# Two-layer transformer trunk with attention, gated convolutional feed-forward and layer norms

A Trainium2 kernel in Tile, and a series of changes to it. Each change is traced through the code, then its result is given.

Weights stream from DRAM as halves of `[P, HW]` into `raw` tiles of `wpool` (seven slots), are split into a high and a low part, and feed TensorE matmuls that accumulate in PSUM tiles of tags `acc` and `at` (four slots each). Parts of the down, value and output projections use a seven-product scheme over quads: `four_sums` forms the sums of a pair of activation blocks, `sum_weights` forms the weight sums in the DRAM tiles `tsum`, and `quad_halves` fixes the order in which `("w", ...)` and `("t", ...)` halves are used. For the down projection the sums of pairs go to `xT` (early), to token columns of `st` and `up` that are no longer needed (`direct`), or to `late_sums`, which takes the `gb0` and `gb1` slots between `early_sums` and the norm vectors. Side work is registered with `at(n, ...)` for a step counted from the present one. The order in which the code issues reads and writes becomes the dependency order, and slots are handed on when the earlier tile's last use is done.

## The inputs

The reference program's inputs, by name, type and shape:

~~~text
x: float32 [1, 256, 2048]
rel_bias: float32 [32, 16]
moba_w_qkv: float32 [1, 2048, 6144]
moba_w_o: float32 [1, 2048, 2048]
swa_w_kv: float32 [2048, 1024]
swa_w_q: float32 [1, 2048, 2048]
swa_sinks: float32 [1, 16]
swa_w_o: float32 [1, 2048, 2048]
ffn_w_up: float32 [2, 2048, 11008]
ffn_conv_w: float32 [2, 3, 11008]
ffn_conv_b: float32 [2, 11008]
ffn_w_down: float32 [2, 5504, 2048]
ln_g: float32 [2, 2, 2048]
ln_b: float32 [2, 2, 2048]
~~~

## The kernel

This version passes the check below. Parts that the changes do not touch are left out, as marked.

~~~python
import math
from contextlib import ExitStack
from itertools import cycle
import numpy as np
import concourse.bass as bass
import concourse.tile as tile
from concourse import mybir
from concourse.masks import make_identity
from concourse._compat import with_exitstack
F32 = mybir.dt.float32
F32R = mybir.dt.float32r
AF = mybir.ActivationFunctionType
ALU = mybir.AluOpType
AX = mybir.AxisListType
P = 128
T = 256
D = 2048
KB = D // P
NH = 16
KVH = 4
GRP = NH // KVH
DFF = 5504
FT = DFF // P
NCH = D // 512
NBUCKET = 32
MAXD = 128
SWA = 128
ALPHA = math.sqrt(2.0)
EPS = 1e-5
NEG = -1e30
SCALE = P ** -0.5
UL = 384
RAW_FIRST = 5
RAW_BUFS = 7
DMA_SCRATCH = 4096
HALF_BUFS = 4
AHEAD = HALF_BUFS - 1
HW = 1024
SHIFT = 8
PAD = 64
LINE = 8
SPARE = 4
WARM = 18
MEASURE = ((36, 38), (4, 3))
ENDING = 4
COLS = 2 * (((0, 4), (4, 8), (8, 12), (12, 16)),)
WINDOW_BLOCKS = 2 * (HALF_BUFS + SPARE)
WINDOW = WINDOW_BLOCKS // 2
OPENING = 4
TURNS = 12
TWO_ORDER = [(k, c) for k in range(12) for c in range(2)] + [(k, c) for c in range(2) for k in range(12, KB)]
QUADS = ((14, 12, 6, 6), (14, 12, 6, 0))
LEAD = ((4, 1), (4, 1))
TRAIL = (11, 4)
WO_LEAD = [(k, c) for c in range(2) for k in range(8, 12)] + [(k, 0) for k in range(12, 14)]
WO_MID = [(14, 0), (15, 0)]
WO_LAST = [(k, 1) for k in range(12, 16)]
S_EARLY = 8
S_DIRECT = 2
S_HELD = 2
SUM_AT = {3: 0, 1: 1, 2: 2, 4: 3}
TWO_QUADS = ((0, 1, 2, 4, 5, 6, 3), (5, 4, 0, 1, 2, 3))
SUMS_AHEAD = (0, 1)
SUMS_AT = {8: 0, 9: 1, 10: 2, 11: 3, 12: 4, 13: 5}
QUAD_LIST = [(l, n, j) for l in range(2) for n in range(4) for j in range(QUADS[l][n] // 2)]
DOWN_QUADS = [[q for q in QUAD_LIST if q[0] == l and q[1] < 2] for l in range(2)]
WO_QUADS = [[(l, 2, j) for j in range(QUADS[l][2] // 2)] for l in range(2)]
def quad_halves(l, n):
    if n >= 2:
        return wo_halves(QUADS[l][n])
    q = QUADS[l][n]
    plain = [(k, c) for c in range(2) for k in range(2 * q, FT)]
    two = lambda *b: ("w", *b, *(plain.pop(0) for _ in range(2 - len(b))))
    order = [two() for _ in range(LEAD[l][n])]
    tight = max(q - (len(plain) - (n * (WINDOW_BLOCKS + 2 * TRAIL[l]) or 6)) // 2, 0)
    for i, j in enumerate(j for j in TWO_QUADS[n] if 2 * j < q):
        for x in range(2):
            a, b = (4 * j + 2 * x, 0), (4 * j + 2 * x + 1, 0)
            sums = [("t", j, 2 * x), ("t", j, 2 * x + 1)]
            if i < tight - (0 if x else q // 2):
                order += [sums[0], two(a, b), sums[1]]
            else:
                order += [sums[0], two(a), sums[1], two(b)]
        order.append(two((4 * j + 1, 1), (4 * j + 3, 1)))
    return order + [two() for _ in range(len(plain) // 2)]
def wo_halves(q):
    halves = lambda bs: [("w", *bs[i:i + 2]) for i in range(0, len(bs), 2)]
    if q == 6:
        order = halves([(2 * p + 1, c) for c in range(2) for p in range(q)] + [(12, 0), (13, 0)])
        for i, j in enumerate((2, 0, 1)):
            t = [("t", j, x) for x in range(4)]
            order += t[:2] + halves([(4 * j, 0), (4 * j + 2, 0)]) + t[2:] + (halves(WO_MID) if i == 0 else [])
# ... lines 93 to 97 left out
    order = halves(WO_LEAD)
    sums, others = [("t", j, i) for j in range(len(q) // 2) for i in range(4)], halves(mid)
    while sums:
        order += [sums.pop(0)] + others[:1]
        others = others[1:]
    return order + others + halves(WO_LAST)
def raw_halves(l, n):
    return [h[1:] for h in quad_halves(l, n) if h[0] == "w"]
@with_exitstack
def trunk(ctx: ExitStack, tc: tile.TileContext, wst, wq, xT_in, x_in, relb, umask, sinks, conv_in, ln_g, ln_b, out):
    nc = tc.nc
    ctx.enter_context(tc.manual_schedule())
    const = ctx.enter_context(tc.tile_pool(name="const", bufs=1))
    stat = ctx.enter_context(tc.tile_pool(name="stat", bufs=4))
    big = ctx.enter_context(tc.tile_pool(name="big", bufs=1))
    wpool = ctx.enter_context(tc.tile_pool(name="wpool", bufs=RAW_BUFS))
    spool = ctx.enter_context(tc.tile_pool(name="spool", bufs=HALF_BUFS))
    psum = ctx.enter_context(tc.tile_pool(name="psum", bufs=4, space=bass.MemoryType.PSUM))
    dram = ctx.enter_context(tc.tile_pool(name="dram", bufs=1, space=bass.MemoryType.DRAM))
    gbp = ctx.enter_context(tc.tile_pool(name="gbp", bufs=1))
    tsum = {q: dram.tile([4, P, HW], F32, name=f"t{i}") for i, q in enumerate(QUAD_LIST)}
    source, used = [], iter(range(wst.shape[0]))
    def next_halves(width, shift=0):
        return [(wst[next(used)], shift) for _ in range(width * D // (P * HW))]
    def next_quads(l, n):
        return [(tsum[l, n, h[1]][h[2]] if h[0] == "t" else wst[next(used)], 0) for h in quad_halves(l, n)]
    for l, width in enumerate((D, KVH * P)):
        if QUADS[l][3]:
            source += next_halves(D // 2) + next_halves(D, SHIFT) + next_quads(l, 3) + next_halves(D, SHIFT)
        else:
            source += next_halves(width) + next_halves((2 * D, KVH * P + D)[l], SHIFT)
        source += next_quads(l, 2) + next_halves(D // 2) if QUADS[l][2] else next_halves(D)
        source += next_halves(2 * DFF, SHIFT) + next_quads(l, 0) + next_quads(l, 1)
    source, shifts = zip(*source)
    n_halves = len(source)
    raws, halves, aside = {}, {}, {}
    todo = {"load": 0, "high": 0, "low": 0}
    reach, placed = {}, {}
    def pieces(u):
        return (slice(0, HW // 2), slice(HW // 2, HW)) if u < RAW_FIRST else (slice(0, HW),)
    def load_weights(behind=None):
        u = todo["load"]
        if u < n_halves:
            raws[u] = wpool.tile([P, HW], F32, name="raw")
# ... lines 142 to 146 left out
    def home(tile, j):
        return [tile[:, k:k + 2, :].rearrange("p a b -> p (a b)") for k in (4 * j, 4 * j + 2)]
    def high_upto(i, behind=None):
        while todo["high"] <= min(i, n_halves - 1):
# ... lines 151 to 153 left out
            else:
                wh = spool.tile([P, HW], F32R, name="wh")
                wl = spool.tile([P, HW + PAD], F32R, name="wl")[:, shifts[s]:shifts[s] + HW]
# ... lines 157 to 164 left out
    def low_piece(s, c):
        wh, wl = placed[s]
        nc.vector.tensor_tensor(out=wl[:, c], in0=raws[s][:, c], in1=wh[:, c].bitcast(F32), op=ALU.subtract)
# ... lines 168 to 179 left out
    def at(n, f, *a, first=False):
        fs = before.setdefault(slot["now"] + n, [])
        fs.insert(0 if first else len(fs), (f, a))
    def soon(n, f, *a):
        ahead_of_splits.setdefault(slot["now"] + n, []).append((f, a))
    def pe_at(n, f, *a):
        behind.setdefault(slot["now"] + n, []).append((f, a))
    def run(agenda):
        for n in sorted(n for n in agenda if n <= slot["now"]):
            for f, a in agenda.pop(n):
                f(*a)
    def step():
        run(behind)
        slot["now"] += 1
# ... lines 194 to 207 left out
    big.tile([P, LINE], F32, name="gap")
    xT = big.tile([P, KB, 2 * T], F32R, name="xT")
    res = big.tile([P, 2, D], F32, name="res")
    st = big.tile([P, NH, 2 * T], F32R, name="st")
    def load_input():
        xc = res.rearrange("p t (a c) -> p (t a) c", c=T)
        def load_x(k, n=2, queue=nc.sync):
            queue.dma_start(xc[:, k:k + n], xT_in[:, k:k + n, :])
        def split_x(k, n=2):
            ks = slice(k, k + n)
            nc.scalar.activation(xT[:, ks, 0:T], xc[:, ks], AF.Copy)
            nc.vector.tensor_tensor(out=xT[:, ks, T:2 * T], in0=xc[:, ks], in1=xT[:, ks, 0:T].bitcast(F32),
                                    op=ALU.subtract)
# ... lines 221 to 237 left out
    def load_residual(t):
        nc.sync.dma_start(res[:, t, :], x_in[t * P:(t + 1) * P, :])
    for t in range(2):
        at(84 + 6 * t, load_residual, t)
    ident = const.tile([P, P], F32, name="ident")
    make_identity(nc, ident)
    warm = psum.tile([P, 512], F32, name="at")
    for _ in range(WARM):
        nc.tensor.transpose(warm[:, 0:P], ident, ident)
    few = const.tile([P, 56], F32, name="few")
# ... lines 248 to 253 left out
    sk = const.tile([P, NH], F32, name="sk")
    nsk = const.tile([P, NH], F32, name="nsk")
    def load_sinks():
        nc.sync.dma_start(sk, bass.AP(tensor=sinks.tensor, offset=sinks.offset, ap=[[0, P], [1, NH]]))
    at(98, load_sinks)
    def sum_weights(q, i):
        w, t = wq[QUAD_LIST.index(q)], tsum[q]
        def add(o, a):
            nc.gpsimd.dma_start(o, a, accum_op=ALU.add, max_dma_last_dim=8 * HW)
# ... lines 263 to 266 left out
        else:
            add(t[i - 4], t[(0, 2)[i - 6]])
    def plan_sums(quads, n0, period):
        for j, q in enumerate(quads):
            for i, m in ((0, 0), (1, 2), (4, 4), (2, 5), (5, 6), (3, 8), (6, 9), (7, 13)):
                at(n0 + int(j * period + m), sum_weights, q, i)
    def sums_at_end(q):
        for n, i in enumerate((0, 1, 4, 2, 5, 3, 6, 7)):
            at(1 + n, sum_weights, q, i)
    def load_bias(bias, l, h0, h1):
        (nc.gpsimd if l else nc.sync).dma_start(bias[:, h0:h1, :], relb[:, h0:h1, :])
    def mask_bias(bias, mask, h0, h1):
        b = bias[:, h0:h1, :]
        nc.vector.scalar_tensor_tensor(b, b, 1 / SCALE, mask.to_broadcast([P, h1 - h0, 2 * P]), op0=ALU.mult, op1=ALU.add)
    def cols(w, j):
        return w[:, j * P:(j + 1) * P]
    def ws_unit(acc):
        o = acc[:, 0:T]
        def high(wh, k, j, stop=False):
            nc.tensor.matmul(acc, cols(wh, j), xT[:, k, :], start=(k == 0), stop=stop)
        def low(wl, k, j):
            nc.tensor.matmul(o, cols(wl, j), xT[:, k, 0:T], start=False, stop=False)
# ... lines 289 to 303 left out
        def row(n, first):
            o, moving = (acc[:, 0:T], slice(0, T)) if n else (acc, slice(0, 2 * T))
            for k in range(KB):
                nc.tensor.matmul(o, cols(pair[k // 8][n], k % 8), xT[:, k, moving], start=(first and k == 0),
                                 stop=(not first and k == KB - 1), skip_group_check=True)
# ... lines 309 to 319 left out
        def high(u, t, ks):
            part = lambda a: a.rearrange("p (s t c) -> p s t c", s=2, t=2)[:, :, t, :]
            for k in ks:
                nc.tensor.matmul(part(accs[u]), cols(pair[u][k // 8][0], k % 8), part(xT[:, k, :]),
                                 start=(t == 0 and k == 0), stop=False)
# ... lines 325 to 340 left out
        def __init__(self, src, nk):
            self.src, self.nk, self.half, self.pos = src, nk, None, 0
        def block(self, ahead=AHEAD):
            if self.pos % 2 == 0:
                self.half = take(ahead)
            j = self.pos % 2
            self.pos += 1
            return [w[:, j * 512:(j + 1) * 512] for w in self.half]
# ... lines 349 to 390 left out
    def acc_tile():
        return psum.tile([P, 512], F32, name="acc")
    def minus(out, a, b):
        nc.vector.tensor_tensor(out=out, in0=a, in1=b, op=ALU.subtract)
    def by_block(a):
        return a.rearrange("p (a b) -> p a b", b=P)
    def four_sums(f, out):
        nc.vector.tensor_tensor(out=by_block(out[:, 0:T]), in0=by_block(f[:, 0, :]), in1=f[:, :, P:T], op=ALU.subtract)
        s = lambda i: out[:, i * P:(i + 1) * P]
        minus(s(2), s(1), f[:, 0, 0:P])
        nc.vector.tensor_tensor(out=s(3), in0=f[:, 1, 0:P], in1=s(2), op=ALU.add)
    def pair_sums(y, f, sm, a, b):
        def whole():
            z = y.bitcast(F32)
            nc.vector.tensor_tensor(out=f, in0=z[:, :, 0:T], in1=z[:, :, T:2 * T], op=ALU.add)
        def combine():
            four_sums(f, sm)
        return whole, combine, lambda: split_four(sm, a, b)
    def split_four(sm, a, b):
        nc.scalar.activation(a, by_block(sm), AF.Copy)
        minus(b, by_block(sm), a.bitcast(F32))
    def scale_shift():
        return [gbp.tile([P, D], F32, name=f"gb{i}") for i in range(2)]
    def two_chunks(l, which, n, src, quad_sums, fold, measure, at_end, scratch, at_half={}):
# ... lines 415 to 441 left out
        def bank(key):
            if key not in banks:
                banks[key] = acc_tile() if isinstance(key, tuple) else psum.tile([P, 512], F32, name="at")
            return banks[key]
# ... lines 446 to 454 left out
        def evac(n, t, acc):
            fold(n, t, acc)
            if measure:
                measure(n, t)
        def combine_banks(o, a, b, op):
            nc.vector.tensor_tensor(out=o, in0=a, in1=b, op=op)
# ... lines 461 to 464 left out
        for hx, ps in enumerate(steps):
# ... lines 466 to 477 left out
            if ready and hx == max(first_end, quads_end):
# ... lines 479 to 481 left out
                for t in range(2):
                    if measure and at_end:
                        at(MEASURE[l][0] + t if which == 0 else 4, measure, n, t)
            if not ready and hx == quads_end:
                chain(close)
            if not ready and hx == first_end:
                for t in range(2):
                    at(0 if close else max(9 - (first_end - quads_end), t), evac, n, t, banks[0, t])
        return [banks[1, t] for t in range(2)]
    def project_out(src, nk, li, homes, preload, turnover=None, paired=None, early_sums=None, wo_sums=None, src_pair=None, direct=None, held=()):
# ... lines 492 to 494 left out
        if paired is not None:
            n_here = sum(len(quad_halves(l, n)) for n in range(2))
        elif QUADS[l][2]:
            n_here = len(quad_halves(l, 2)) + nk
        w0 = nexth["i"] + n_here - WINDOW
        n0 = w0 + WINDOW
        after = homes is not None
        aside.update({w0 + j: (xT, j) for j in range(SPARE)})
        def settle():
            ring, h = homes()
            aside.update({w0 - len(ring) + j: x for j, x in enumerate(ring) if x})
            aside.update({w0 + SPARE + j: h[j] for j in range(4)})
            aside.update({n0 + 4: h[4], n0 + 5: h[5], n0 + 6: h[0], n0 + 7: h[1]})
            first = w0 - len(ring) - AHEAD
            for i in range(first, w0 + 3):
                reach[i] = i + min(AHEAD + (i - first) * 3 // 5, len(ring) - 1)
            for i, s in enumerate((4, 6, 7, 9, 11, 12, 13), w0 - 4):
                reach[i] = min(max(reach[i], w0 + s), n0 + 5)
        stats = stat.tile([P, 2, NCH + 1, 6], F32, name="stats", bufs=1, padded_shape=[P, 2, NCH + 1, 8])
        opened = set()
        def load_gb():
            for i, a in enumerate((ln_g, ln_b)):
                nc.gpsimd.dma_start(gb[i], bass.AP(tensor=a.tensor, offset=a.offset + li * D, ap=[[0, P], [1, D]]))
        def load_gb_piece(n, i):
            a, c = (ln_g, ln_b)[i], slice(n * 512, (n + 1) * 512)
            nc.sync.dma_start(gb[i][:, c], bass.AP(tensor=a.tensor, offset=a.offset + li * D + n * 512,
                                                   ap=[[0, P], [1, 512]]))
        def add(out, a, b):
            nc.vector.tensor_tensor(out=out, in0=a, in1=b, op=ALU.add)
        ag, rs = {}, {}
        if not after:
            ms = stat.tile([P, 6], F32R, name="ms", bufs=1)
            parts = stat.tile([P, 6, 12], F32R, name="parts", bufs=1)
            as_rows = dram.tile([6, (NCH - 1) * 512], F32, name="rows")
# ... lines 529 to 536 left out
        def measure(n, t):
            nc.vector.bn_stats(stats[:, t, n, :], res[:, t, n * 512:(n + 1) * 512])
        def evac(n, t, acc):
            fold(n, t, acc)
            measure(n, t)
        def sums(p):
            return pair_sums(src_pair(p), paired[:, 0:2 * T].rearrange("p (a b) -> p a b", b=T),
                             paired[:, 2 * T:2 * T + 512], *quad_sums(p))
        def split_sums(p):
            a, b = (xT[:, 2 * p + i:2 * p + 4:2, :] for i in range(2))
            f = early_sums[p // 4][:, p % 4 * 512:(p % 4 + 2) * 512].rearrange("p (a b) -> p a b", b=512)
            nc.scalar.activation(a, f, AF.Copy)
            minus(b, f, a.bitcast(F32))
        def quad_sums(p):
            if wo_sums:
                return wo_sums(p)
            if p < S_EARLY:
                return by_block(xT[:, 2 * p, :]), by_block(xT[:, 2 * p + 1, :])
            if p < first_late:
                return direct(p)
            s, o = late_sums[(p - first_late) // 2], (p - first_late) % 2 * 1024
            return by_block(s[:, o:o + 512]), by_block(s[:, o + 512:o + 1024])
        def both_chunks(n, which, scratch, at_half={}):
            return two_chunks(l, which, n, src, quad_sums, fold, measure, after or not n, scratch, at_half)
        def moments(t):
            ag[t] = next(ring["ag"])
            nc.vector.bn_aggr(ag[t], stats[:, t, 0:NCH if after or not t else NCH + 1, :])
            sd = next(ring["sd"])
            nc.scalar.activation(sd, ag[t][:, 1:2], AF.Sqrt, bias=eps, scale=1.0)
            if t and after:
                nc.scalar.activation(junk, eps, preload)
            rs[t] = next(ring["rs"])
            return sd
        def norm(t, c):
            cs = slice(c[0] * P, c[1] * P)
            z = res[:, t, cs]
            nc.vector.scalar_tensor_tensor(z, z, ag[t][:, 0:1], gb[0][:, cs], op0=ALU.subtract, op1=ALU.mult)
            nc.vector.scalar_tensor_tensor(z, z, rs[t], gb[1][:, cs], op0=ALU.mult, op1=ALU.add)
            if not after:
                nc.sync.dma_start(out[t * P:(t + 1) * P, cs], z)
        def row_parts():
            sg = few[:, 0:24].rearrange("p (i c) -> p i c", i=2)
            for i, a in enumerate((ln_g, ln_b)):
                nc.gpsimd.dma_start(sg[:, i, :], bass.AP(tensor=a.tensor, offset=a.offset + li * D,
                                                         ap=[[12, P], [1, 12]]))
# ... lines 582 to 589 left out
        def rows():
            nc.gpsimd.dma_start(paired[0:6, 0:(NCH - 1) * 512], as_rows)
            for c, w in ((0, 1024), (1024, 512)):
                rank.append(wpool.tile([P, HW], F32R, name="raw")[0:6, 0:w])
                nc.scalar.activation(rank[-1], paired[0:6, c:c + w], AF.Copy)
        def scaled(n):
            z = res[:, 1, n * 512:(n + 1) * 512]
            nc.vector.tensor_tensor(out=z, in0=z, in1=gb[0][:, n * 512:(n + 1) * 512], op=ALU.mult)
        def last_piece(i):
            z = res[:, 1, (NCH - 1) * 512:]
# ... lines 600 to 604 left out
        def centre(half):
            z = slice(D - 512 + half * 256, D - 256 + half * 256)
            nc.vector.scalar_tensor_tensor(res[:, 1, z], res[:, 1, z], ag[1][:, 0:1], gb[0][:, z],
                                           op0=ALU.subtract, op1=ALU.mult)
        def split_third():
            z = res[:, 1, 2 * 512:3 * 512]
            hl = wpool.tile([P, HW], F32R, name="raw")
            one = wpool.tile([P, HW], F32R, name="raw")[:, 0:P]
# ... lines 613 to 616 left out
        def finish(sd):
            part = lambda n, c=slice(0, 512): res[:, 1, n * 512:(n + 1) * 512][:, c]
            halves_of = (slice(0, 256), slice(256, 512))
            def store(n, c=slice(0, 512)):
                nc.sync.dma_start(out[P:2 * P, n * 512:(n + 1) * 512][:, c], part(n, c))
            def last_chunk(c):
                z = part(NCH - 1, c)
                nc.vector.scalar_tensor_tensor(z, z, rs[1], gb[1][:, D - 512:][:, c], op0=ALU.mult, op1=ALU.add)
                store(NCH - 1, c)
            mean = ag[1][:, 0:1]
            nc.gpsimd.tensor_copy(ms[:, 0:2], mean.to_broadcast([P, 2]))
            nc.gpsimd.tensor_tensor(out=ms[:, 2:3], in0=mean, in1=ms[:, 0:1].bitcast(F32), op=ALU.subtract)
            nc.scalar.activation(ms[:, 3:5], sd.to_broadcast([P, 2]), AF.Copy)
            sums = [psum.tile([P, 512], F32, name="at") for n in range(NCH - 1)]
            for n in range(2):
                nc.tensor.matmul(sums[n], ident, part(n), start=True, stop=False)
            for i in range(2):
                nc.tensor.matmul(sums[2], third[0], third[1 + i], start=(i == 0), stop=False)
            centre(0)
            nc.vector.reciprocal(rs[1], sd)
            minus(ms[:, 5:6], sd, ms[:, 3:4].bitcast(F32))
            pt = psum.tile([P, 512], F32, name="at")
            nc.tensor.transpose(pt[0:6, 0:P], ms.bitcast(F32), ident)
            msT = wpool.tile([P, HW], F32R, name="raw")[0:6, 0:P]
            nc.scalar.activation(msT, pt[0:6, 0:P], AF.Copy)
            for n in range(NCH - 1):
                nc.tensor.matmul(sums[n], msT, rank[n // 2][:, n % 2 * 512:n % 2 * 512 + 512], start=False, stop=True)
            last_chunk(halves_of[0])
            nc.scalar.activation(part(0), sums[0], AF.Copy, scale=rs[1])
            centre(1)
            last_chunk(halves_of[1])
            store(0)
            nc.scalar.activation(part(2), sums[2], AF.Copy, scale=rs[1])
            for c in halves_of:
                nc.vector.tensor_scalar(part(1, c), sums[1][:, c], rs[1], None, op0=ALU.mult)
                store(1, c)
            store(2)
        def turn(t, c):
            k0, k1 = c
            w = (k1 - k0) * P
            pt = psum.tile([P, 512], F32, name="at")
# ... lines 658 to 662 left out
        def low(t, c, pt):
            ks = slice(*c)
            nc.vector.tensor_tensor(out=xT[:, ks, T + t * P:T + (t + 1) * P], in0=pt,
                                    in1=xT[:, ks, t * P:(t + 1) * P].bitcast(F32), op=ALU.subtract)
        def late(t, i):
            last = i == WINDOW - 1
            if t == 0 and not after and i == WINDOW // 2:
                for s in range(2):
                    measure(NCH - 2, s)
                for n in range(NCH - 1):
                    scaled(n)
                split_third()
            if t == 0 and last:
                evac(NCH - 1, 0, accs[0])
                sd = moments(0)
# ... lines 678 to 680 left out
                if not after:
                    rows()
            if t == 1 and after:
                first = 3 if paired is None else 4
                if first <= i < first + 4:
                    c = COLS[0][i - first]
                    low(0, c, turn(0, c))
                if 5 <= i < 7:
                    high_upto(n0 + i + 1)
            if t == 1 and last:
                if after:
                    evac(NCH - 1, 1, accs[1])
                else:
                    last_piece(1)
                sd = moments(1)
                if after:
                    nc.vector.reciprocal(rs[1], sd)
                else:
                    finish(sd)
        if paired is not None:
            first_late = S_EARLY + S_DIRECT
            late_sums = [gbp.tile([P, D], F32R, name=f"gb{1 - i}") for i in range((QUADS[l][0] - first_late + 1) // 2)]
            gb = scale_shift()
            both = quad_halves(l, 0) + quad_halves(l, 1)
            last_of = lambda p0, p1=FT: max(i for i, h in enumerate(both) if h[0] == "w" and
                                            any(p0 <= k // 2 < min(p1, QUADS[l][i >= len(quad_halves(l, 0))])
                                                for k, _ in h[1:]))
            quads_end = last_of(0)
            for n in range(NCH):
                if after:
                    at(last_of(0) + 1 + 2 * n, load_gb_piece, n, 1)
                    at(last_of(first_late + 2) + 5 + 4 * n, load_gb_piece, n, 0)
                else:
                    for i in range(2):
                        at(quads_end - 4 + 2 * n + i, load_gb_piece, n, i)
            for i, p in ((1, 0), (2, 4), (3, 6), (6, 2)):
                at(i, split_sums, p)
            for i, sm in enumerate(held):
                at(4 + i, split_four, sm, *quad_sums(first_late + i))
            for p in range(first_late + len(held), QUADS[l][0]):
                for i, f in enumerate(sums(p)):
                    at(S_EARLY + 3 + 6 * (p - first_late - len(held)) + i, f)
            accs = both_chunks(0, 0, lambda: paired)
            for t in range(2):
                at(0, fold, 1, t, accs[t])
                at(MEASURE[l][1] + 3 * t, measure, 1, t)
            if after:
                settle()
            if not after:
                at(40, row_parts)
            accs = both_chunks(2, 1, lambda: paired)
            nc.scalar.activation(junk, eps, AF.Sqrt)
            if not after:
                accs.append(acc_tile())
            else:
                sums_at_end(WO_QUADS[1][0])
            mv.tilewise(accs, nk - WINDOW_BLOCKS, WINDOW_BLOCKS, late, None if after else lambda: last_piece(0))
            return lambda c: norm(1, c), (lambda c: turn(1, c), lambda c, pt: low(1, c, pt))
        gb = scale_shift()
        if QUADS[l][2]:
            quads_end = max(i for i, h in enumerate(quad_halves(l, 2)) if h[0] == "t" or h[1][0] < 2 * QUADS[l][2])
            for i in range(2 * NCH):
                at(quads_end + AHEAD + 1 + i, load_gb_piece, i // 2, i % 2)
            accs = both_chunks(0, 2, lambda: turnover.work.rearrange("p a b -> p (a b)"), {16: (turnover, settle)})
            for t in range(2):
                at(4, evac, 1, t, accs[t])
        else:
            load_gb()
        for n in range(2 if QUADS[l][2] else 0, NCH):
            accs = [acc_tile(), acc_tile()]
            if n == 1 and turnover:
                turnover()
            if n == 1 and after:
                settle()
            if n < NCH - 1:
# ... lines 756 to 758 left out
            else:
                nc.scalar.activation(junk, eps, AF.Sqrt)
                sums_at_end(DOWN_QUADS[l][SUMS_AHEAD[l]])
                mv.chunk(accs, late=late)
        return lambda c: norm(1, c), (lambda c: turn(1, c), lambda c, pt: low(1, c, pt))
    def closing(l, h):
        return h == NH - 1 or (l == 0 and h == NH // 2 - 1)
    def attention(pool, l, h, q, vt, k, bias, oT, pair):
        at_tile = lambda: psum.tile([P, 512], F32, name="at")
# ... lines 768 to 770 left out
        S = {}
        tiles = ((0, slice(0, P)), (1, slice(P, 3 * P)))
        def three(o, a, b, stop=True):
            for i, j in ((0, 0), (1, 0), (0, 1)):
                nc.tensor.matmul(o, a[i], b[j], start=(i == j), stop=(stop and j == 1))
        def scores():
            S["ps"] = ps = at_tile()
            nc.tensor.matmul(ps[:, 0:P], qT[:, 0:P], kT[:, 0:P], start=True, stop=True)
            three(ps[:, P:3 * P], (qs[:, 0, :], qs[:, 1, :]), (ks[:, 0, :], ks[:, 1, :]))
        def logits():
            S["L"] = L = pool.tile([P, 3 * P], F32, name="L", bufs=2)
            for t, c in tiles:
                nc.vector.tensor_tensor_reduce(L[:, c], S["ps"][:, c], bias[:, h, (1 - t) * P:2 * P], -SCALE,
                                               nsk[:, h:h + 1] if l else -NEG, ALU.add, ALU.min, nm[:, t:t + 1])
        def exponentials():
            L = S["L"]
            sm = next(ring["sm"])
            for t, c in tiles:
                nc.scalar.activation(L[:, c], L[:, c], AF.Exp, bias=nm[:, t:t + 1], scale=-1.0, accum_out=sm[:, t:t + 1])
            if l:
                es = next(ring["es"])
                nc.scalar.activation(es, nm, AF.Exp, bias=sk[:, h:h + 1], scale=1.0)
                nc.vector.tensor_tensor(out=sm, in0=sm, in1=es, op=ALU.add)
            nc.vector.reciprocal(rs, sm)
            if l == 0:
                for t, c in tiles:
                    nc.vector.tensor_scalar(L[:, c], L[:, c], rs[:, t:t + 1], None, op0=ALU.mult)
        def normalise():
            L = S["L"]
            for t, c in tiles:
                nc.scalar.activation(L[:, c], L[:, c], AF.Copy, scale=rs[:, t:t + 1])
        def transposes():
            S["pt"], L = at_tile(), S["L"]
            pt = S["pt"]
            for j in range(3):
                nc.tensor.transpose(pt[:, j * P:(j + 1) * P], L[:, j * P:(j + 1) * P], ident)
        def probabilities():
            pt = S["pt"]
            if l:
                if h % 2 == 0:
                    pair["p"] = pool.tile([P, 2, 2, 3 * P], F32R, name="PS", bufs=1)
# ... lines 812 to 814 left out
            else:
                S["p"] = o = pool.tile([P, 2, T], F32R, name="PS", bufs=2)
                S["p1"] = p1 = pool.tile([P, P], F32, name="P1", bufs=2)
# ... lines 818 to 848 left out
    def layer_attention(l, rest, stage, turnover):
# ... lines 850 to 875 left out
        bias = pool.tile([P, NH, 2 * P], F32, name="bias", bufs=1)
        mask = pool.tile([P, D], F32, name="xs", bufs=1)[:, None, 0:2 * P]
# ... lines 878 to 888 left out
        def v_group(accs=None):
            if not accs:
                accs = [acc_tile(), acc_tile()]
                Moving(lambda k: xT[:, k, :], KB).chunk(accs)
            return v_evac(accs)
# ... lines 894 to 908 left out
        def v_tiles():
            names = (("vh0", F32R), ("vl0", F32R)) + ((("vh1", F32R), ("vl1", F32R)) if l else (("v1", F32),))
            return [pool.tile([P, 512], dt, name=name, bufs=1 if l else 2) for name, dt in names]
        def v_evac(accs):
            vt = v_tiles()
            def evac():
                for t in range(2):
                    nc.scalar.activation(vt[2 * t], accs[t], AF.Copy)
                    if l or t == 0:
                        minus(vt[2 * t + 1], accs[t], vt[2 * t].bitcast(F32))
# ... lines 919 to 932 left out
            def split_v(vh, vl, o):
                nc.scalar.activation(vh, o, AF.Copy)
                minus(vl, o, vh.bitcast(F32))
# ... lines 936 to 941 left out
        def sum_scratch():
            w = pool.tile([P, 1024], F32, name="fs", bufs=1)
            return w[:, 0:512].rearrange("p (a b) -> p a b", b=T), w[:, 512:]
        def sum_values(p):
            if not places:
                places.extend(gbp.tile([P, D], F32R, name=f"gb{i}") for i in range(2))
            if p == 4:
                places.append(pool.tile([P, D], F32R, name="xs", bufs=1))
            f, sm = sum_scratch()
            return pair_sums(xT[:, 2 * p:2 * p + 2, :], f, sm, *value_sums(p))
        def value_sums(p):
            a = places[p // 2][:, p % 2 * 1024:(p % 2 + 1) * 1024]
            return by_block(a[:, 0:512]), by_block(a[:, 512:])
        def wo_sums(p):
            a = homes[p // 2][:, p % 2 * 1024:(p % 2 + 1) * 1024]
            return by_block(a[:, 0:512]), by_block(a[:, 512:])
        def sum_heads(h):
            if h == 8:
                homes.extend(gbp.tile([P, D], F32R, name=f"gb{i}") for i in range(2))
            if h == 12:
                homes.append(pool.tile([P, D], F32R, name="xs", bufs=1))
# ... lines 963 to 967 left out
        def sum_outputs(p):
            if p >= QUADS[l][2]:
                return None
            if p % 2 == 0:
                homes.append(pool.tile([P, D], F32R, name="xs", bufs=1) if p == 4 else
                             gbp.tile([P, D], F32R, name=f"gb{p // 2}"))
# ... lines 974 to 980 left out
        def feat_unit(name, bufs, split, last=False):
            acc = acc_tile()
            ws_unit(acc)
            o = pool.tile([P, T], F32, name=name, bufs=bufs)
            parts = pool.tile([P, 2, split.stop - split.start], F32R, name=name + "s", bufs=bufs)
# ... lines 986 to 991 left out
            def low():
                minus(parts[:, 1, :], o[:, split], parts[:, 0, :].bitcast(F32))
            def high():
                nc.scalar.activation(parts[:, 0, :], o[:, split], AF.Copy)
                low()
# ... lines 997 to 1017 left out
        else:
            vt = v_group(kept)
            ks = [feat_unit("kT", KVH, slice(0, T)) for _ in range(KVH)]
            for h in range(NH):
                q = feat_unit("qT", 2, slice(P, T), h == NH - 1)
                j = h // GRP
                pair = {"sums": sum_outputs(h // 2)} if h % 2 == 0 else pair
                attention(pool, l, h, q, [v[:, j * P:(j + 1) * P] for v in vt], ks[j], bias, oT, pair)
        return project_out(lambda k: oT[:, k, :], NH, 2 * l, turnover.homes, AF.Gelu_apprx_tanh, turnover,
                           wo_sums=wo_sums if QUADS[l][2] else None)
    class FeedForward:
        def __init__(self, l, stage):
            self.l, self.stage = l, stage
        def __call__(self):
            self.pool = pool = self.stage(f"ffn{self.l}")
            self.up = pool.tile([P, FT - NH, 2 * T], F32R, name="up", bufs=1)
            self.cw = pool.tile([P, FT, 2, 4], F32, name="cw", bufs=1)
            self.work = pool.tile([P, 6, T], F32, name="work", bufs=1)
            self.turn = [0, 1, 0]
            nc.gpsimd.dma_start(self.cw, conv_in[self.l])
        def homes(self):
            x, h = ([(tile, j) for j in range(n)] for tile, n in ((xT, SPARE), (self.up, 6)))
            return x + h[:4] + HALF_BUFS * [None] + h[4:], h
        def place(self, n):
            self.turn[n] ^= 1
            return self.work[:, 2 * n + self.turn[n], :]
        def block(self, k):
            return st[:, k, :] if k < NH else self.up[:, k - NH, :]
        def pair(self, p):
            return st[:, 2 * p:2 * p + 2, :] if 2 * p < NH else self.up[:, 2 * p - NH:2 * p - NH + 2, :]
        def direct(self, p):
            d = 4 * (p - S_EARLY)
            b = st[:, 2 * d:2 * d + 8:2, :] if d < NH // 2 else self.up[:, 2 * d - NH:2 * d - NH + 8:2, :]
            return b[:, :, P:2 * P], b[:, :, T + P:2 * T]
        def run(self, rest):
# ... lines 1053 to 1071 left out
                nc.vector.tensor_tensor(out=h, in0=acc[:, 0:T], in1=h, op=ALU.add)
                nc.vector.tensor_scalar(c, h, w[:, 2:3], w[:, 3:4], op0=ALU.mult, op1=ALU.add)
                nc.vector.scalar_tensor_tensor(c[:, 1:T], h[:, 0:T - 1], w[:, 1:2], c[:, 1:T], op0=ALU.mult, op1=ALU.add)
                nc.vector.scalar_tensor_tensor(c[:, 2:T], h[:, 0:T - 2], w[:, 0:1], c[:, 2:T], op0=ALU.mult, op1=ALU.add)
            def gate(i, g, v):
                nc.vector.tensor_tensor(out=g, in0=g, in1=v, op=ALU.mult)
            def store(i, g):
                b = self.block(i)
                nc.scalar.activation(b[:, 0:T], g, AF.Copy)
                nc.vector.tensor_tensor(out=b[:, T:2 * T], in0=g, in1=b[:, 0:T].bitcast(F32), op=ALU.subtract)
            cs, early, held = {}, [], []
            def sums(p):
                if not early:
                    early.extend(scale_shift())
                four_sums(self.work[:, 2:4, :], early[p // 4][:, p % 4 * 512:(p % 4 + 1) * 512])
            def more_sums(p):
                sm = psum.tile([P, 512], F32, name="at")
                four_sums(self.work[:, 2:4, :], sm)
                if p < S_EARLY + S_DIRECT:
                    at(1, split_four, sm, *self.direct(p))
                else:
                    held.append(sm)
            def after(u, acc):
                i, s = divmod(u, 2)
                cs[s] = self.place(1 + s)
                at(0, conv, i, s, acc, cs[s])
                if s == 0:
                    at(1, nc.scalar.activation, cs[0], cs[0], AF.Gelu_apprx_tanh)
                else:
                    at(0, gate, i, cs[0], cs[1])
                    at(1, store, i, cs[0])
                    if i % 2 and i < 2 * S_EARLY:
                        at(1, sums, i // 2)
                    elif i % 2 and i < 2 * (S_EARLY + S_DIRECT + S_HELD):
                        at(1, more_sums, i // 2)
            mine = DOWN_QUADS[l][SUMS_AHEAD[l] + 1:]
            plan_sums(mine, 0, (4 * FT - 18) / (len(mine) + 1.5))
            accs = [acc_tile() for _ in range(OPENING)]
            def opened(u):
                after(u, accs[u])
                if u < 2:
                    split_upto(n0 + 2 * OPENING + 2 * u + 1)
            ws_opening(accs, between, opened)
            for u in range(OPENING, 2 * FT):
                acc = acc_tile()
                if u < TURNS:
                    ws_unit(acc)
                else:
                    ws_turns(acc, u % 2 == 1)
                after(u, acc)
            homes = None
            if l == 0:
                x, h = ([(tile, j) for j in range(n)] for tile, n in ((xT, SPARE), (st, 4)))
                homes = lambda: (x + HALF_BUFS * [None], h + [(self.up, j) for j in range(2)])
            return project_out(self.block, FT, 2 * l + 1, homes, AF.Exp,
                               paired=self.work.rearrange("p a b -> p (a b)"), early_sums=early, src_pair=self.pair,
                               direct=self.direct, held=held)
    with ExitStack() as held:
        def stage(name):
            held.close()
            return held.enter_context(tc.tile_pool(name=name, bufs=2))
        rest = None
# ... lines 1134 to 1136 left out
def _bucket(d):
    n = np.maximum(d, 0)
    me = NBUCKET // 2
    nf = np.maximum(n, 1).astype(np.float32)
    large = me + (np.log(nf / np.float32(me)) / np.float32(math.log(MAXD / me)) * np.float32(NBUCKET - me)).astype(np.int32)
    return np.where(n < me, n, np.minimum(large, NBUCKET - 1))
def _distance():
    return P + np.arange(P)[:, None] - np.arange(2 * P)
def _masks():
    d = _distance()
    return np.stack([np.where(m, 0.0, NEG) for m in (d >= 0, (d >= 0) & (d < SWA))]).astype(np.float32)
def _by_distance(rel_bias):
    return rel_bias[_bucket(_distance())].transpose(0, 2, 1)
def _still(w):
    k, n = w.shape
    return w.reshape(2, k // P // 2, P, n // P, P).transpose(3, 0, 2, 1, 4).reshape(n // P, 2, P, HW)
def _moving(w):
    k, n = w.shape
    b = w.reshape(k // P, P, n // 512, 512).transpose(2, 0, 1, 3).reshape(-1, 2, P, 512)
    return b.transpose(0, 2, 1, 3).reshape(-1, P, HW)
def _moving_two(w):
    b = w.reshape(KB, P, 2, 512)
    return np.stack([b[k, :, c] for k, c in TWO_ORDER]).reshape(-1, 2, P, 512).transpose(0, 2, 1, 3).reshape(-1, P, HW)
def _paired(w, l, n):
    b = w.reshape(-1, P, 2, 512)
    seq = np.stack([b[k, :, c] for h in raw_halves(l, n) for k, c in h])
    return seq.reshape(-1, 2, P, 512).transpose(0, 2, 1, 3).reshape(-1, P, HW)
def _quads(w_down, w_o, w_v):
    def block(l, n, k, c):
        w, c = ((w_down[l], c), (w_down[l], 2 + c), (w_o[l], c), (w_v, 2 + c))[n]
        return w[k * P:(k + 1) * P, c * 512:(c + 1) * 512]
    def half(l, n, j, i, c):
        return np.concatenate([block(l, n, 4 * j + 2 * x + i, c) for x in range(2)], 1)
    return np.stack([np.stack([half(*q, i, c) for i, c in ((0, 0), (1, 1), (1, 0), (0, 1))]) for q in QUAD_LIST])
def _stream(w_qkv, w_o0, w_kv, w_q, w_o1, w_up, w_down):
    parts = []
    q, k, v = (w_qkv[:, i * D:(i + 1) * D] for i in range(3))
    for g in range(4):
        c = slice(512 * g, 512 * (g + 1))
        if g == 0:
            parts.append(_moving_two(v[:, 0:1024]))
        if g == 2:
            parts.append(_paired(v[:, 1024:], 0, 3))
        parts.append(np.stack([_still(k[:, c]), _still(q[:, c])], 1).reshape(-1, P, HW))
    def ffn(l):
        up = w_up[l]
        parts.append(np.stack([_still(up[:, :DFF]), _still(up[:, DFF:])], 1).reshape(-1, P, HW))
        for n in range(2):
            parts.append(_paired(w_down[l][:, n * 1024:(n + 1) * 1024], l, n))
    def wo(l, w):
        if QUADS[l][2]:
            parts.append(_paired(w[:, 0:1024], l, 2))
            parts.append(_moving(w[:, 1024:]))
        else:
            parts.append(_moving(w))
# ... lines 1192 to 1199 left out
def kernel(**inputs):
# ... lines 1201 to 1221 left out
    for name, v in host.items():
        v = np.ascontiguousarray(v)
        arrays[f"in_{name}_dram"] = v
        ap[name] = nc.dram_tensor(f"in_{name}_dram", v.shape, mybir.dt.from_np(v.dtype), kind="ExternalInput").ap()
    o = nc.dram_tensor("out_0_dram", (T, D), F32, kind="ExternalOutput").ap()
# ... lines 1227 to 1232 left out
~~~

## The check

Each version is built for the chip and then run in the instruction-level simulator with its race detector on. The run must end, and the outputs must be finite and agree with the reference within bounds. A version can fail by a data race (a PSUM bank conflict among them), a semaphore race, a deadlock, NaN or inf, wrong values, a read of memory that it has not written, or a refusal by the build. The simulator fills memory that was never written with NaN and refuses most reads of bytes that still belong to an earlier tile. Tile gives a tile its slot at its first write; tiles of one tag take their slots in the order in which the code first writes them, while other ready work may be reordered; a deadlock over slots is found when the kernel is built.

## Change 1, to the kernel above

~~~diff
--- before.py
+++ after.py
@@ -49,17 +49,17 @@
 OPENING = 4
 TURNS = 12
 TWO_ORDER = [(k, c) for k in range(12) for c in range(2)] + [(k, c) for c in range(2) for k in range(12, KB)]
-QUADS = ((14, 12, 6, 6), (14, 12, 6, 0))
+QUADS = ((16, 12, 6, 6), (16, 12, 6, 0))
 LEAD = ((4, 1), (4, 1))
 TRAIL = (11, 4)
 WO_LEAD = [(k, c) for c in range(2) for k in range(8, 12)] + [(k, 0) for k in range(12, 14)]
 WO_MID = [(14, 0), (15, 0)]
 WO_LAST = [(k, 1) for k in range(12, 16)]
 S_EARLY = 8
-S_DIRECT = 2
+S_DIRECT = 3
 S_HELD = 2
 SUM_AT = {3: 0, 1: 1, 2: 2, 4: 3}
-TWO_QUADS = ((0, 1, 2, 4, 5, 6, 3), (5, 4, 0, 1, 2, 3))
+TWO_QUADS = ((0, 1, 6, 2, 4, 5, 7, 3), (5, 4, 0, 1, 2, 3))
 SUMS_AHEAD = (0, 1)
 SUMS_AT = {8: 0, 9: 1, 10: 2, 11: 3, 12: 4, 13: 5}
 QUAD_LIST = [(l, n, j) for l in range(2) for n in range(4) for j in range(QUADS[l][n] // 2)]
@@ -554,7 +554,8 @@
                 return by_block(xT[:, 2 * p, :]), by_block(xT[:, 2 * p + 1, :])
             if p < first_late:
                 return direct(p)
-            s, o = late_sums[(p - first_late) // 2], (p - first_late) % 2 * 1024
+            i = p - first_late if p < first_late + 4 else p - first_late - 2
+            s, o = late_sums[i // 2], i % 2 * 1024
             return by_block(s[:, o:o + 512]), by_block(s[:, o + 512:o + 1024])
         def both_chunks(n, which, scratch, at_half={}):
             return two_chunks(l, which, n, src, quad_sums, fold, measure, after or not n, scratch, at_half)
@@ -699,12 +700,13 @@
                     finish(sd)
         if paired is not None:
             first_late = S_EARLY + S_DIRECT
-            late_sums = [gbp.tile([P, D], F32R, name=f"gb{1 - i}") for i in range((QUADS[l][0] - first_late + 1) // 2)]
+            late_sums = [gbp.tile([P, D], F32R, name=f"gb{1 - i}") for i in range(2)]
             gb = scale_shift()
             both = quad_halves(l, 0) + quad_halves(l, 1)
-            last_of = lambda p0, p1=FT: max(i for i, h in enumerate(both) if h[0] == "w" and
-                                            any(p0 <= k // 2 < min(p1, QUADS[l][i >= len(quad_halves(l, 0))])
-                                                for k, _ in h[1:]))
+            last_of = lambda p0, p1=FT, m=1: max(i for i, h in enumerate(both) if i < len(quad_halves(l, 0)) or m
+                                                 if (h[0] == "t" and p0 // 2 == h[1] and p1 < FT) or h[0] == "w" and
+                                                 any(p0 <= k // 2 < min(p1, QUADS[l][i >= len(quad_halves(l, 0))])
+                                                     for k, _ in h[1:]))
             quads_end = last_of(0)
             for n in range(NCH):
                 if after:
@@ -717,9 +719,12 @@
                 at(i, split_sums, p)
             for i, sm in enumerate(held):
                 at(4 + i, split_four, sm, *quad_sums(first_late + i))
-            for p in range(first_late + len(held), QUADS[l][0]):
+            for p in range(first_late + len(held), first_late + 4):
                 for i, f in enumerate(sums(p)):
                     at(S_EARLY + 3 + 6 * (p - first_late - len(held)) + i, f)
+            for p in range(first_late + 4, QUADS[l][0]):
+                for i, f in enumerate(sums(p)):
+                    at(last_of(p - 2, p - 1, 0) + 2 + i, f)
             accs = both_chunks(0, 0, lambda: paired)
             for t in range(2):
                 at(0, fold, 1, t, accs[t])
@@ -1087,10 +1092,12 @@
             def more_sums(p):
                 sm = psum.tile([P, 512], F32, name="at")
                 four_sums(self.work[:, 2:4, :], sm)
-                if p < S_EARLY + S_DIRECT:
+                if p < S_EARLY + S_DIRECT - 1:
                     at(1, split_four, sm, *self.direct(p))
-                else:
-                    held.append(sm)
+                    return
+                held.append(sm)
+                if p == S_EARLY + S_DIRECT:
+                    at(1, split_four, held.pop(0), *self.direct(p - 1))
             def after(u, acc):
                 i, s = divmod(u, 2)
                 cs[s] = self.place(1 + s)
@@ -1105,7 +1112,7 @@
                     elif i % 2 and i < 2 * (S_EARLY + S_DIRECT + S_HELD):
                         at(1, more_sums, i // 2)
             mine = DOWN_QUADS[l][SUMS_AHEAD[l] + 1:]
-            plan_sums(mine, 0, (4 * FT - 18) / (len(mine) + 1.5))
+            plan_sums(mine, 0, (4 * FT - 6) / (len(mine) + 1.5))
             accs = [acc_tile() for _ in range(OPENING)]
             def opened(u):
                 after(u, accs[u])
~~~

It widens the first down chunk to sixteen pairs, gives pair 15 the home of pair 13, and delays the `split_four` of pair 10. Two things are to be checked: whether pair 15's sums enter `late_sums[1]` after pair 13's last read there and before quad 7's first, and whether `direct(10)` is written only once `store` has filled the `up` blocks it lies in.

With `LEAD` 4, `tight` is 12, so the first chunk has four leading plain halves, seven halves for each of its first four quads and eight for each of the last four. The order 0, 1, 6, 2, 4, 5, 7, 3 puts quad 6 at 18 to 24 and quad 7 at 48 to 55. Pair 13 has `i` = 2 and pair 15 has `i` = 15 - 11 - 2 = 2, so both use `late_sums[1]` at offset 0. `last_of(13, 14, 0)` is 24, and `sums(15)` runs at 26, 27 and 28. Only the third function, `split_four`, writes the home: four halves after quad 6, twenty before quad 7.

`direct(10)` has `d` = 8, hence `self.up[:, 0:8:2, :]`, which is blocks 16, 18, 20 and 22. Block 22 belongs to pair 11. `more_sums(10)` only appends its tile. `more_sums(11)`, queued behind the `store` of block 23, pops that tile and registers its split one step later, when all four blocks are stored. Both chunk groups treat pairs 0 to 11 as quads, and `held` is left with pairs 11 and 12.

Verdict: it passes the check.

Result: the version passed the check.

## Change 2, on top of change 1

~~~diff
--- before.py
+++ after.py
@@ -36,7 +36,7 @@
 HALF_BUFS = 4
 AHEAD = HALF_BUFS - 1
 HW = 1024
-SHIFT = 8
+SHIFT = 56
 PAD = 64
 LINE = 8
 SPARE = 4
@@ -50,14 +50,14 @@
 TURNS = 12
 TWO_ORDER = [(k, c) for k in range(12) for c in range(2)] + [(k, c) for c in range(2) for k in range(12, KB)]
 QUADS = ((16, 12, 6, 6), (16, 12, 6, 0))
-LEAD = ((4, 1), (4, 1))
+LEAD = ((7, 1), (7, 1))
 TRAIL = (11, 4)
 WO_LEAD = [(k, c) for c in range(2) for k in range(8, 12)] + [(k, 0) for k in range(12, 14)]
 WO_MID = [(14, 0), (15, 0)]
 WO_LAST = [(k, 1) for k in range(12, 16)]
 S_EARLY = 8
 S_DIRECT = 3
-S_HELD = 2
+S_HELD = 4
 SUM_AT = {3: 0, 1: 1, 2: 2, 4: 3}
 TWO_QUADS = ((0, 1, 6, 2, 4, 5, 7, 3), (5, 4, 0, 1, 2, 3))
 SUMS_AHEAD = (0, 1)
@@ -715,13 +715,10 @@
                 else:
                     for i in range(2):
                         at(quads_end - 4 + 2 * n + i, load_gb_piece, n, i)
-            for i, p in ((1, 0), (2, 4), (3, 6), (6, 2)):
+            for i, p in ((1, 4), (2, 6), (4, 0), (5, 2)):
                 at(i, split_sums, p)
-            for i, sm in enumerate(held):
-                at(4 + i, split_four, sm, *quad_sums(first_late + i))
-            for p in range(first_late + len(held), first_late + 4):
-                for i, f in enumerate(sums(p)):
-                    at(S_EARLY + 3 + 6 * (p - first_late - len(held)) + i, f)
+            for i, n in enumerate((3, 4, 6, 7)):
+                at(n, split_four, held[i], *quad_sums(first_late + i))
             for p in range(first_late + 4, QUADS[l][0]):
                 for i, f in enumerate(sums(p)):
                     at(last_of(p - 2, p - 1, 0) + 2 + i, f)
@@ -1112,7 +1109,7 @@
                     elif i % 2 and i < 2 * (S_EARLY + S_DIRECT + S_HELD):
                         at(1, more_sums, i // 2)
             mine = DOWN_QUADS[l][SUMS_AHEAD[l] + 1:]
-            plan_sums(mine, 0, (4 * FT - 6) / (len(mine) + 1.5))
+            plan_sums(mine, 0, (4 * FT - 18) / (len(mine) + 1.5))
             accs = [acc_tile() for _ in range(OPENING)]
             def opened(u):
                 after(u, accs[u])
~~~

It raises `LEAD` to 7, `S_HELD` to 4 and `SHIFT` to 56, reorders `split_sums` and the held splits, and shortens the `plan_sums` period. Two things are to be checked: whether four held `at` tiles are released before `two_chunks` needs their slots, and whether each `early_sums` tile is fully read by `split_sums` before a held split writes the `late_sums` tile of its tag.

`more_sums` now covers pairs 8 to 14. Pair 10's tile is split one step after `more_sums(11)`, so when pair 14 takes its `at` tile only 11, 12 and 13 are waiting: four tiles in four slots, while the units use `acc_tile()`. `LEAD` 7 makes halves 0 to 6 plain, and the first quad half, `("t", 0, 0)`, is half 7. The held tiles are split at 3, 4, 6 and 7, so three slots are open before half 7 and the fourth opens in its step.

`late_sums[0]` has tag `gb1`, which `early_sums[1]` (pairs 4 to 7) held. `split_sums` 4 and 6 run at 1 and 2, and pairs 11 and 12 enter at 3 and 4. `late_sums[1]` has tag `gb0`, which `early_sums[0]` held. `split_sums` 0 and 2 run at 4 and 5, and pairs 13 and 14 enter at 6 and 7.

`tight` is 15, so quad 6 stands at 21 to 27 and quad 7 at 49 to 55. Pair 15 is split at 31, between them. A `wl` slice ends at 56 + 1024 = 1080 of 1088.

Verdict: it passes the check.

Result: the version passed the check.

## Change 3, to the kernel above

~~~diff
--- before.py
+++ after.py
@@ -56,10 +56,10 @@
 WO_MID = [(14, 0), (15, 0)]
 WO_LAST = [(k, 1) for k in range(12, 16)]
 S_EARLY = 8
-S_DIRECT = 2
+S_DIRECT = 3
 S_HELD = 2
 SUM_AT = {3: 0, 1: 1, 2: 2, 4: 3}
-TWO_QUADS = ((0, 1, 2, 4, 5, 6, 3), (5, 4, 0, 1, 2, 3))
+TWO_QUADS = ((0, 1, 6, 2, 4, 5, 7, 3), (5, 4, 0, 1, 2, 3))
 SUMS_AHEAD = (0, 1)
 SUMS_AT = {8: 0, 9: 1, 10: 2, 11: 3, 12: 4, 13: 5}
 QUAD_LIST = [(l, n, j) for l in range(2) for n in range(4) for j in range(QUADS[l][n] // 2)]
@@ -1087,10 +1087,12 @@
             def more_sums(p):
                 sm = psum.tile([P, 512], F32, name="at")
                 four_sums(self.work[:, 2:4, :], sm)
-                if p < S_EARLY + S_DIRECT:
+                if p < S_EARLY + S_DIRECT - 1:
                     at(1, split_four, sm, *self.direct(p))
-                else:
-                    held.append(sm)
+                    return
+                held.append(sm)
+                if p == S_EARLY + S_DIRECT:
+                    at(1, split_four, held.pop(0), *self.direct(p - 1))
             def after(u, acc):
                 i, s = divmod(u, 2)
                 cs[s] = self.place(1 + s)
~~~

It sets `S_DIRECT` to 3, moves quad 6 to third place in the first chunk, and splits pair 10's sums one pair later through `held`. Two things are to be checked: whether `direct(10)` names bytes already stored and not needed again when `split_four` writes them, and whether the sums of pairs 12 and 13 are in `late_sums` before quad 6 reads them.

`direct(10)` has `d` = 8 and names `self.up[:, 0:8:2, :]`, blocks 16, 18, 20 and 22, in columns `P:2 * P` and `T + P:2 * T`. The last of these blocks is stored in pair 11. `more_sums(10)` appends its tile to `held`; `more_sums(11)` stands behind the `store` of block 23 and registers `split_four` for the next step, after all four stores. The columns are the second token tile of even blocks. That tile enters the scheme through `four_sums`, which reads `self.work`, and `plain` starts at block 24 in one chunk group and 28 in the other, so no plain half needs blocks 16 to 22.

`first_late` is 11 and `held` is left with pairs 11 and 12, split at 4 and 5 into `late_sums[0]`. Pair 13 has index 2, so it goes to `late_sums[1]`, one of (14 - 11 + 1) // 2 = 2 tiles, at steps 11, 12 and 13. Entry 7 of the order fails `2 * j < q`. With `tight` 6, quads 0 and 1 take halves 4 to 19 and quad 6 begins at 20, seven halves after pair 13's `split_four`.

Verdict: it passes the check.

Result: the version passed the check.

## Change 4, on top of change 1

~~~diff
--- before.py
+++ after.py
@@ -59,7 +59,7 @@
 S_DIRECT = 3
 S_HELD = 2
 SUM_AT = {3: 0, 1: 1, 2: 2, 4: 3}
-TWO_QUADS = ((0, 1, 6, 2, 4, 5, 7, 3), (5, 4, 0, 1, 2, 3))
+TWO_QUADS = ((0, 1, 2, 4, 5, 6, 7, 3), (5, 4, 0, 1, 2, 3))
 SUMS_AHEAD = (0, 1)
 SUMS_AT = {8: 0, 9: 1, 10: 2, 11: 3, 12: 4, 13: 5}
 QUAD_LIST = [(l, n, j) for l in range(2) for n in range(4) for j in range(QUADS[l][n] // 2)]
~~~

It puts the first chunk's quads in the order 0, 1, 2, 4, 5, 6, 7, 3, so that quad 7 directly follows quad 6. Two things are to be checked: whether pair 15's sums, scheduled from `last_of(p - 2, p - 1, 0) + 2`, are written before quad 7's first read of them, and whether they are written after quad 6's last read of pair 13's sums.

With `LEAD` 4 and `tight` 12, the first four quads take seven halves each and the others eight. In the order 0, 1, 2, 4, 5, 6, 7, 3, quad 6 stands at 40 to 47 and quad 7 at 48 to 55. `last_of(13, 14, 0)` is therefore 47. The three functions of `sums(15)` are registered for 49, 50 and 51, and only the third, `split_four`, writes pair 15's home.

Quad 7's halves run `("t", 7, 0)` at 48, a `("w", ...)` half at 49, `("t", 7, 1)` at 50. `_quads` concatenates a block for each `x in range(2)`, so every such half holds weights for pair 14 and for pair 15. The products of halves 48 and 50 read `late_sums[1]` at offset 0 before step 51. That home was last filled by pair 13, at step 13, so weights of pair 15 multiply sums of pair 13.

The second place holds: 51 comes after quad 6's last half, 47. The reads and writes are ordered as the code issues them, so there is no race. Columns 0 to 1023 of the down projection accumulate wrong products in both layers.

Verdict: it gives wrong values.

Result: the version gave wrong values.

~~~text
output 0 (1, 256, 2048): relative error 1.010e-01 (under 2e-2 is asked for); farthest at (0, 212, 673): 0.8677980303764343 for -0.11298762261867523
~~~

## Change 5, on top of change 3

~~~diff
--- before.py
+++ after.py
@@ -56,10 +56,10 @@
 WO_MID = [(14, 0), (15, 0)]
 WO_LAST = [(k, 1) for k in range(12, 16)]
 S_EARLY = 8
-S_DIRECT = 3
+S_DIRECT = 2
 S_HELD = 2
 SUM_AT = {3: 0, 1: 1, 2: 2, 4: 3}
-TWO_QUADS = ((0, 1, 6, 2, 4, 5, 7, 3), (5, 4, 0, 1, 2, 3))
+TWO_QUADS = ((0, 1, 2, 4, 5, 6, 3), (5, 4, 0, 1, 2, 3))
 SUMS_AHEAD = (0, 1)
 SUMS_AT = {8: 0, 9: 1, 10: 2, 11: 3, 12: 4, 13: 5}
 QUAD_LIST = [(l, n, j) for l in range(2) for n in range(4) for j in range(QUADS[l][n] // 2)]
~~~

It returns `S_DIRECT` to 2 and `TWO_QUADS` to its earlier order, while `more_sums` keeps the delayed split of the last direct pair. Two things are to be checked: whether `held` contains exactly the tiles of pairs 10 and 11, in that order, when `project_out` reads it, and whether the `at` slots suffice while pair 9's tile waits for its `split_four`.

With `S_DIRECT` 2 the branch `if p < S_EARLY + S_DIRECT - 1:` takes pair 8 alone. `more_sums(9)` appends its tile. `more_sums(10)` appends its own, finds `p == S_EARLY + S_DIRECT`, and evaluates `held.pop(0)` at once, which removes pair 9's tile and hands it to `direct(9)`. The guard `i < 2 * (S_EARLY + S_DIRECT + S_HELD)` is `i < 24`, so pair 11 at `i` = 23 is the last to append. `held` is then 10, 11, and `first_late` is 10, so `quad_sums(first_late + i)` gives their two homes in `late_sums[0]`. The loop over later pairs begins at 10 + 2 = 12.

Pair 9's `at` tile lives from `i` = 19 to one step past `i` = 21. Beside it stands only pair 10's; from `i` = 23 the live ones are 10 and 11. That is two of four slots, and the units accumulate in tag `acc`. `direct(9)` is `st[:, 8:16:2, :]`, blocks 8 to 14, all stored by `i` = 14, so the later write lands on finished blocks. Quad 4, its first reader, begins at half 28 of the down projection.

Verdict: it passes the check.

Result: the version passed the check.

## Change 6, on top of change 1

~~~diff
--- before.py
+++ after.py
@@ -554,8 +554,10 @@
                 return by_block(xT[:, 2 * p, :]), by_block(xT[:, 2 * p + 1, :])
             if p < first_late:
                 return direct(p)
-            i = p - first_late if p < first_late + 4 else p - first_late - 2
-            s, o = late_sums[i // 2], i % 2 * 1024
+            i, o = (p - first_late) // 2, (p - first_late) % 2 * 1024
+            if i == len(late_sums):
+                late_sums.append(wpool.tile([P, HW], F32R, name="raw"))
+            s = late_sums[i]
             return by_block(s[:, o:o + 512]), by_block(s[:, o + 512:o + 1024])
         def both_chunks(n, which, scratch, at_half={}):
             return two_chunks(l, which, n, src, quad_sums, fold, measure, after or not n, scratch, at_half)
~~~

It gives pair 15's sums a separate tile of tag `raw` from `wpool`, instead of the home of pair 13. Two things are to be checked: whether the weight loads can still get `raw` slots, without a circular wait, while that tile occupies one of `RAW_BUFS`, and whether pair 15's sums are written before quad 7's first read and kept until its last.

`sums(15)` calls `quad_sums(15)` while `project_out` sets up, but the slot is taken at the first write. That write is `nc.scalar.activation(a, by_block(sm), AF.Copy)` in `split_four`, at step 24 + 2 + 2 = 28. `wpool` has `RAW_BUFS = 7` slots of tag `raw`, and `load_weights` takes one per half under the guard `u < n_halves`; no slot is kept for another user. At step 28 the read-ahead holds all seven, for halves whose splits stand later in the code.

The activation waits for one of the seven. A loaded tile is given back only when `low_piece` has read `raws[s]` on VectorE. Under `tc.manual_schedule()` those subtracts stand behind `split_four`'s own `minus(b, by_block(sm), a.bitcast(F32))`, and the Trainium skill's PSUM page states that VectorE's queue is strict FIFO. That `minus` reads `a`, which the waiting activation has to write. Seven slots are held, an eighth is wanted, and none comes back.

The second place is in order: step 28 precedes quad 7's first half, 48, and the home is shared with no pair. The circle at `raw` closes before that matters.

Verdict: it deadlocks.

Result: the version deadlocked.

~~~text
DeadlockException: Deadlock detected!
Tile raw_8540 (needed by I-8950, InstActivation from kernel.py::410) is waiting for a slot of tag 'raw' (without tag= or offset=, a tile's tag is its name) of pool 'wpool' (bufs=7); all of that tag's slots are held by raw_8872, raw_8884, raw_8896, raw_8908, raw_8920, raw_8933, raw_8948.
If the tiles on a line above must be live at the same time, raise bufs= for their tag or give some of them another tag.
  line 1236, in kernel: with tile.TileContext(nc) as tc:
~~~

## Change 7, on top of change 3

~~~diff
--- before.py
+++ after.py
@@ -49,7 +49,7 @@
 OPENING = 4
 TURNS = 12
 TWO_ORDER = [(k, c) for k in range(12) for c in range(2)] + [(k, c) for c in range(2) for k in range(12, KB)]
-QUADS = ((14, 12, 6, 6), (14, 12, 6, 0))
+QUADS = ((16, 12, 6, 6), (16, 12, 6, 0))
 LEAD = ((4, 1), (4, 1))
 TRAIL = (11, 4)
 WO_LEAD = [(k, c) for c in range(2) for k in range(8, 12)] + [(k, 0) for k in range(12, 14)]
@@ -59,7 +59,7 @@
 S_DIRECT = 3
 S_HELD = 2
 SUM_AT = {3: 0, 1: 1, 2: 2, 4: 3}
-TWO_QUADS = ((0, 1, 6, 2, 4, 5, 7, 3), (5, 4, 0, 1, 2, 3))
+TWO_QUADS = ((0, 1, 2, 4, 5, 6, 7, 3), (5, 4, 0, 1, 2, 3))
 SUMS_AHEAD = (0, 1)
 SUMS_AT = {8: 0, 9: 1, 10: 2, 11: 3, 12: 4, 13: 5}
 QUAD_LIST = [(l, n, j) for l in range(2) for n in range(4) for j in range(QUADS[l][n] // 2)]
@@ -554,7 +554,10 @@
                 return by_block(xT[:, 2 * p, :]), by_block(xT[:, 2 * p + 1, :])
             if p < first_late:
                 return direct(p)
-            s, o = late_sums[(p - first_late) // 2], (p - first_late) % 2 * 1024
+            i, o = (p - first_late) // 2, (p - first_late) % 2 * 1024
+            if i == len(late_sums):
+                late_sums.append(wpool.tile([P, HW], F32R, name="raw"))
+            s = late_sums[i]
             return by_block(s[:, o:o + 512]), by_block(s[:, o + 512:o + 1024])
         def both_chunks(n, which, scratch, at_half={}):
             return two_chunks(l, which, n, src, quad_sums, fold, measure, after or not n, scratch, at_half)
@@ -699,7 +702,7 @@
                     finish(sd)
         if paired is not None:
             first_late = S_EARLY + S_DIRECT
-            late_sums = [gbp.tile([P, D], F32R, name=f"gb{1 - i}") for i in range((QUADS[l][0] - first_late + 1) // 2)]
+            late_sums = [gbp.tile([P, D], F32R, name=f"gb{1 - i}") for i in range(2)]
             gb = scale_shift()
             both = quad_halves(l, 0) + quad_halves(l, 1)
             last_of = lambda p0, p1=FT: max(i for i, h in enumerate(both) if h[0] == "w" and
@@ -1107,7 +1110,7 @@
                     elif i % 2 and i < 2 * (S_EARLY + S_DIRECT + S_HELD):
                         at(1, more_sums, i // 2)
             mine = DOWN_QUADS[l][SUMS_AHEAD[l] + 1:]
-            plan_sums(mine, 0, (4 * FT - 18) / (len(mine) + 1.5))
+            plan_sums(mine, 0, (4 * FT - 6) / (len(mine) + 1.5))
             accs = [acc_tile() for _ in range(OPENING)]
             def opened(u):
                 after(u, accs[u])
~~~

It widens the first chunk to sixteen pairs with quads 6 and 7 adjacent, puts pair 15's sums in a `raw` tile of `wpool`, and lengthens the `plan_sums` period. Two things are to be checked: whether weight loads can obtain `raw` slots, without a circular wait, while that tile lives, and whether the sums of pairs 13 to 15 are written before their quads read them.

With sixteen pairs and `first_late` 11, `quad_sums(15)` computes `i` = 2, equal to `len(late_sums)`, and appends a tile of tag `raw`. Its first write is the activation of `split_four`, registered for step 8 + 3 + 6 * 2 + 2 = 25. `wpool` has `RAW_BUFS = 7` slots, which `load_weights` fills half after half while `u < n_halves`. At step 25 all seven belong to halves loaded ahead, and their splits come later in the code.

So `nc.scalar.activation(a, by_block(sm), AF.Copy)` waits for a slot. Each of the seven is freed only after `low_piece` reads `raws[s]` on VectorE. In the order of `tc.manual_schedule()` these stand behind `minus(b, by_block(sm), a.bitcast(F32))`, and the Trainium skill's PSUM page gives VectorE a strict FIFO queue. That `minus` needs `a` from the waiting activation, and the circle is closed with eight tiles for seven slots.

The second place raises nothing: pairs 13, 14 and 15 are due at 13, 19 and 25, while quad 6 starts at half 40 and quad 7 at 48. The longer period ends the weight sums at step 150 of 172. The `raw` wait is what stops the build.

Verdict: it deadlocks.

Result: the version deadlocked.

~~~text
DeadlockException: Deadlock detected!
Tile raw_8540 (needed by I-8914, InstActivation from kernel.py::410) is waiting for a slot of tag 'raw' (without tag= or offset=, a tile's tag is its name) of pool 'wpool' (bufs=7); all of that tag's slots are held by raw_8834, raw_8848, raw_8860, raw_8872, raw_8884, raw_8897, raw_8912.
If the tiles on a line above must be live at the same time, raise bufs= for their tag or give some of them another tag.
  line 1232, in kernel: with tile.TileContext(nc) as tc:
~~~

## Change 8, on top of change 2

~~~diff
--- before.py
+++ after.py
@@ -59,7 +59,9 @@
 S_DIRECT = 3
 S_HELD = 4
 SUM_AT = {3: 0, 1: 1, 2: 2, 4: 3}
-TWO_QUADS = ((0, 1, 6, 2, 4, 5, 7, 3), (5, 4, 0, 1, 2, 3))
+LATE_HOMES = (0, 1, 2, 3, 2, 1, 3)
+LATE_SUMS = ((15, 6, 2), (16, 6, 8), (17, 7, 2))
+TWO_QUADS = ((0, 6, 1, 2, 7, 4, 5, 8, 3), (5, 4, 0, 1, 2, 3))
 SUMS_AHEAD = (0, 1)
 SUMS_AT = {8: 0, 9: 1, 10: 2, 11: 3, 12: 4, 13: 5}
 QUAD_LIST = [(l, n, j) for l in range(2) for n in range(4) for j in range(QUADS[l][n] // 2)]
@@ -1109,7 +1111,7 @@
                     elif i % 2 and i < 2 * (S_EARLY + S_DIRECT + S_HELD):
                         at(1, more_sums, i // 2)
             mine = DOWN_QUADS[l][SUMS_AHEAD[l] + 1:]
-            plan_sums(mine, 0, (4 * FT - 18) / (len(mine) + 1.5))
+            plan_sums(mine, 0, (4 * FT - 6) / (len(mine) + 1.5))
             accs = [acc_tile() for _ in range(OPENING)]
             def opened(u):
                 after(u, accs[u])
~~~

It reorders the first chunk's quads with 6 second and 7 fifth, adds two constants and an entry 8 to that order, and lengthens the `plan_sums` period. Two things are to be checked: whether pair 15's sums are written between quad 6's last read of pair 13's and quad 7's first read, and whether quad 6's `tsum` halves are summed before `load_weights` reads them.

Entry 8 fails `2 * j < q`, since 16 is not below 16, and the diff adds no line that reads `LATE_HOMES` or `LATE_SUMS`. The order is 0, 6, 1, 2, 7, 4, 5, 3. With `LEAD` 7 and `tight` 15 the first seven quads take seven halves each, so quad 6 stands at 14 to 20 and quad 7 at 35 to 41. Pairs 12, 13 and 14 are split at steps 4, 6 and 7, before quad 6. `last_of(13, 14, 0)` is 20, so `sums(15)` runs at 22, 23 and 24. Its `split_four` comes four halves after quad 6 and eleven before quad 7.

Quad 6 is sixth in layer 0's `mine`, with period 166 / 14.5, so its steps run from 57 to 70. In layer 1 it is fifth, with period 166 / 13.5, from 49 to 62. Its first `tsum` half is number 172 + 14 = 186. Seven `raw` slots and `AHEAD` = 3 let a load lead by ten halves, to 176, long after the sums. The host packs with `raw_halves`, which reads the same `quad_halves`, so the stream follows the new order.

Verdict: it passes the check.

Result: the version passed the check.
